# A change to a kernel

A Trainium2 kernel in Tile. Each change is traced through the code before it is run; then its result is given, and at the end why.

## The inputs

From the reference program:

~~~python
D_MODEL = 1024
BATCH = 1
SEQ = 1024
DEPTH = 2
CHUNK = 64
EPS = 1e-6
GMLP_BLOCK = 128
A_HEADS = 4
A_WIDTH = D_MODEL // 2
A_HEAD_DIM = A_WIDTH // A_HEADS
POOL_WINDOWS = (2, 4, 8, 16)
B_GROUPS = len(POOL_WINDOWS)
B_WIDTH = D_MODEL // 2
B_GROUP_DIM = B_WIDTH // B_GROUPS
AB_IN_WIDTH = 2 * A_WIDTH + B_WIDTH
AB_OUT_WIDTH = A_WIDTH + B_WIDTH
RWKV_HEAD_DIM = 64
RWKV_HEADS = D_MODEL // RWKV_HEAD_DIM
DECAY_RANK = max(32, round(1.8 * D_MODEL ** 0.5 / 32) * 32)
AAA_RANK = max(32, round(1.8 * D_MODEL ** 0.5 / 32) * 32)
MV_RANK = max(32, round(1.3 * D_MODEL ** 0.5 / 32) * 32)
GATE_RANK = max(32, round(0.6 * D_MODEL ** 0.8 / 32) * 32)
GN_EPS = 64e-5
FFN_HIDDEN = ((8 * D_MODEL // 3 + 255) // 256) * 256
N_EVEN = (DEPTH + 1) // 2
N_ODD = DEPTH // 2
kernel_name = "hybrid_gmlp_pool_rwkv7_stream_encoder"
~~~

The reference program's inputs, by name, type and shape:

~~~text
x: float32 [1, 1024, 1024]
mix_norm: float32 [2, 1024]
ffn_norm: float32 [2, 1024]
final_norm: float32 [1024]
ab_w_in: float32 [1, 1024, 1536]
ab_w_out: float32 [1, 1024, 1024]
sgu_gain: float32 [1, 512]
sgu_w_s: float32 [1, 4, 128, 128]
sgu_bias: float32 [1, 4, 128]
pool_w: float32 [1, 4, 128, 128]
pool_scale: float32 [1, 512]
rwkv_mu: float32 [1, 6, 1024]
rwkv_w_r: float32 [1, 1024, 1024]
rwkv_w_k: float32 [1, 1024, 1024]
rwkv_w_v: float32 [1, 1024, 1024]
rwkv_w_o: float32 [1, 1024, 1024]
rwkv_w0: float32 [1, 1024]
rwkv_w1: float32 [1, 1024, 64]
rwkv_w2: float32 [1, 64, 1024]
rwkv_a0: float32 [1, 1024]
rwkv_a1: float32 [1, 1024, 64]
rwkv_a2: float32 [1, 64, 1024]
rwkv_g1: float32 [1, 1024, 160]
rwkv_g2: float32 [1, 160, 1024]
rwkv_k_k: float32 [1, 1024]
rwkv_k_a: float32 [1, 1024]
rwkv_r_k: float32 [1, 16, 64]
rwkv_ln_w: float32 [1, 1024]
rwkv_ln_b: float32 [1, 1024]
rwkv_v0: float32 [0, 1024]
rwkv_v1: float32 [0, 1024, 32]
rwkv_v2: float32 [0, 32, 1024]
ffn_w_gate: float32 [2, 1024, 2816]
ffn_w_up: float32 [2, 1024, 2816]
ffn_w_down: float32 [2, 2816, 1024]
~~~

## The kernel

This version passes the check below. Parts that the changes do not touch are left out, as marked.

~~~python
import math
from contextlib import ExitStack
import concourse.bass as bass
import concourse.tile as tile
from concourse import mybir
from concourse.masks import make_identity
from concourse._compat import with_exitstack
F32 = mybir.dt.float32
F32R = mybir.dt.float32r
AF = mybir.ActivationFunctionType
ALU = mybir.AluOpType
PSUM = bass.MemoryType.PSUM
DRAM = bass.MemoryType.DRAM
P = 128
D = 1024
T = 1024
KT = D // P
HT = 512
# ... lines 19 to 31 left out
LATER = (4, 5, 6, 7, 8, 9, 10)
# ... lines 33 to 41 left out
):
    nc = tc.nc
    act, dve, pool, pe, sp = nc.scalar, nc.vector, nc.gpsimd, nc.tensor, nc.sync
# ... lines 45 to 49 left out
        def tile(self, shape, dt, **kw):
            n = math.prod(shape[1:])
            if n % 64 == 0:
                return self.pl.tile(shape, dt, **kw)
            t = self.pl.tile([shape[0], n + -n % 64], dt, **kw)[:, :n]
            if len(shape) == 3:
                t = t.rearrange("p (a b) -> p a b", b=shape[2])
            elif len(shape) == 4:
                t = t.rearrange("p (a b c) -> p a b c", b=shape[2], c=shape[3])
            return t
    def open_pool(**kw):
        es = ExitStack()
        pl = es.enter_context(tc.tile_pool(reuse_waits="tile", **kw))
        return pl if kw["name"].startswith("wp") else Lines(pl), es
# ... lines 64 to 66 left out
    wst = Lines(ctx.enter_context(tc.tile_pool(name="wst", bufs=3, side="left")))
    dram = ctx.enter_context(tc.tile_pool(name="dram", bufs=1, space=DRAM))
# ... lines 69 to 82 left out
    acts, dests, splits, makes = set(), {}, {}, {}
    def push(key, parts, view=lambda t: t, dest=None):
        plan.append((key, parts, view, dest))
    def load_at(i):
# ... lines 87 to 90 left out
        raw = wst.tile([P, D], F32, tag="raw", name="raw")
# ... lines 92 to 96 left out
    def split_at(i):
# ... lines 98 to 102 left out
        key, _, view, dest = plan[i]
# ... lines 104 to 106 left out
        raw = raws[i]
        to = (dest or whl)()
        if to is None:
            return
        hi, lo = to
        splits.get(key[0], lambda i, *t: split(*t))(key[1], view(raw), view(hi), view(lo))
        ready[i] = hi, lo
    def take(key):
        i = pos[0]
        assert plan[i][0] == key, (plan[i][0], key)
        pos[0] += 1
        split_at(i)
        load_at(i + 1)
        if i + 1 in raws:
            load_at(i + 2)
        split_at(i + 1)
        return ready.pop(i)
    def split(src, hi, lo, eng=None):
        act.activation(hi, src, AF.Copy)
        (eng or dve).tensor_tensor(out=lo, in0=src, in1=hi.bitcast(F32), op=ALU.subtract)
    rows = [slice(0, 64), slice(64, 128)]
    def stack(los):
        def go(n, src, dst, _):
            act.activation(dst, src, AF.Copy)
            r = los[n]
            dve.tensor_tensor(out=dst[r], in0=src[r], in1=dst[r].bitcast(F32), op=ALU.subtract)
# ... lines 133 to 139 left out
    def colblk(w, m, n=P):
        return [(
            lambda raw: raw.rearrange("p (k m) -> p k m", m=P)[:, :, :n],
            w[:, m : m + n].rearrange("(k p) m -> p k m", p=P),
        )]
# ... lines 145 to 165 left out
        for gi, g in enumerate(groups):
# ... lines 167 to 204 left out
    def push_proj(h, nxt=None):
# ... lines 206 to 221 left out
    def push_act(key, src, n=HT):
        acts.add(key)
        for i in range(4):
            yield push((key, i), [(lambda raw: raw.rearrange("p (k t) -> p k t", k=2)[:, :, :n], src[:, 2 * i : 2 * i + 2, :n])],
                 lambda t: t.rearrange("p (k t) -> p k t", k=2)[:, :, :n], dest=lambda i=i: dests[key](i))
# ... lines 227 to 232 left out
    while D0A[-1][-1] < 21:
        f = D0A[-1][-1] + 1
        D0A.append(list(range(f, f + 2 + len(D0A) % 2)))
# ... lines 236 to 238 left out
    hm_d = [dram.tile([P, KT, HT], F32, name=f"hm_d{h}") for h in range(2)]
    hid_d = [dram.tile([P, 22, 2, HT], F32, name=f"hid_d{h}") for h in range(2)]
    wa_d = [dram.tile([P, D], F32, name=f"wa_d{n}") for n in range(2)]
    y_d = [dram.tile([P, KT, HT], F32, name=f"y_d{h}") for h in range(2)]
    h_d = {(h, i): dram.tile([P, KT, HT], F32, name=f"h_d{h}{i}") for h in range(2) for i in range(2)}
    n_d = [dram.tile([P, KT, HT], F32, name=f"n_d{h}") for h in range(2)]
    def push_beside(h, events):
        for i, e in enumerate(events):
# ... lines 247 to 251 left out
    def push_o(h):
        w = rwkv_w_o[0].rearrange("(q a r d) m -> a r d q m", a=2, r=2, d=64)
        return [
            lambda m=m: push(("o", h, m), [
                (lambda raw, a=a, r=r: raw.rearrange("p (q r m) -> p q r m", r=2, m=P)[a * 64 : a * 64 + 64, :, r, :],
# ... lines 257 to 262 left out
    def push_pair(l, i, n, j):
        return colblk((ffn_w_gate, ffn_w_up)[n][l], (2 * i + j) * P)
    FRONT = [(i, 2 * i + j, n, False) for i in PLAIN for j in range(2) for n in range(2)]
    FRONT += [(i, 2 * i, n, True) for i, n in mats(FIRST)]
    for i, f, n, _ in FRONT:
        push(("first", f, n), push_pair(0, i, n, f % 2))
    for i, n in mats(PORDER):
        for j in range(2):
            push((f"full{j}", i, n), push_pair(0, i, n, j))
    def push_d(l, h, groups):
        for g in groups:
            for f in g:
                push(("d", l, h, f), rowblk(ffn_w_down[l], f * P), dest=lambda f=f: dests.get((h, f), lambda: None)())
# ... lines 276 to 281 left out
        e()
    push_d(0, 1, D0B[1])
    o_first = push_o(0)
    o_first[0]()
    push_beside(1, [lambda: None] + o_first[1:] + push_f(1, 0, G1A[0]))
    push_proj(1, ("n1", n_d[1]))
    hid1_d = [dram.tile([P, 22, 2, HT], F32, name=f"hid1_d{h}") for h in range(2)]
    hs_d = [dram.tile([P, KT, HT], F32, name=f"hs_d{h}") for h in range(2)]
    nb_d = dram.tile([P, KT, HT], F32, name="nb_d")
# ... lines 291 to 297 stand in the diff
            next(between, None)
            next(between, None)
    for e in ffn_events(TAIL, True):
        if e == ("d", TAIL[-1]):
            push_units(UNITS[:AHEAD_IN])
        if e[0] != "d":
            push_ffn_event(1, 0, *e)
    push_units(UNITS[AHEAD_IN : AHEAD_IN + 2])
    for go in push_o(1):
        go()
    push_units(UNITS[AHEAD_IN + 2 :])
    for f in range(2 * LATER[0]):
        for kind in "gu":
            push_ffn_event(1, 1, kind, f)
    makes["Full0"] = lambda i: None
# ... lines 313 to 321 stand in the diff
    xlp, xlp_es = open_pool(name="xl0", bufs=1, side="left")
    actp, actp_es = open_pool(name="act0", bufs=1, side="left")
    hb_pool, hb_es = open_pool(name="hb", bufs=1, side="left")
    ha_pool, ha_es = open_pool(name="ha", bufs=1, side="left")
    hB = hb_pool.tile([P, KT, HT], F32, name="hB")
    hA = ha_pool.tile([P, KT, HT], F32, name="hA")
    H = [hA, hB]
    psum = {}
    def open_psum(name, tags):
        es = ExitStack()
        pl = es.enter_context(tc.tile_pool(name=name, bufs=1, space=PSUM, reuse_waits="tile"))
# ... lines 333 to 337 left out
    def mmt():
        return pst("mm")
    def auxt():
        return pst("aux")
    FULL = {"mm": ("mm", 8)}
    DENSE = {"mm": ("mm", 5), "aux": ("aux", 3)}
    MIXED = {"mm": ("mm", 3), "aux": ("sm", 4), "sm": ("sm", 4)}
    PROJ = {"mm": ("mm", 3), "aux": ("aux", 4), "bo": ("bo", 1)}
    ps_es = open_psum("psd0", DENSE)
    def hsl(h):
        return slice(h * HT, (h + 1) * HT)
    newest = [None]
    def mm3(o, whi, wlo, xhi, xlo, first, last):
        pe.matmul(o, whi, xhi, start=first, stop=False)
        pe.matmul(o, whi, xlo, start=False, stop=False)
        newest[0] = pe.matmul(o, wlo, xhi, start=False, stop=last).ins
    def rsqrt(t):
        pool.tensor_tensor(out=t, in0=t, in1=mhalf[:, : t.shape[1]], op=ALU.pow)
    def norm_sums(h):
        acc = nt.tile([P, HT], F32, tag="nacc", bufs=1, name="nacc")
        act.activation(acc, H[h][:, 0, :], AF.Square)
        for k in range(1, KT):
            sq = nt.tile([P, HT], F32, tag="nsq", bufs=2, name="nsq")
            act.activation(sq, H[h][:, k, :], AF.Square)
            dve.tensor_tensor(out=acc, in0=acc, in1=sq, op=ALU.add)
        return acc
    def running_sums(h):
        acc = []
        def add(m):
            if not acc:
                acc.append(nt.tile([P, HT], F32, tag="nacc", bufs=1, name="nacc"))
            sq = nt.tile([P, HT], F32, tag="nsq", bufs=2, name="nsq") if m else acc[0]
            act.activation(sq, H[h][:, m, :], AF.Square)
# ... lines 371 to 380 left out
    def norm_rows(ms, scale=1.0):
        rs = ns.tile([P, 4], F32, tag="nrs", bufs=2, name="nrs")
        dve.tensor_scalar(out=rs, in0=ms, scalar1=scale, scalar2=EPS, op0=ALU.mult, op1=ALU.add)
        rsqrt(rs)
        dg = nt.tile([P, 4, P], F32, tag="nsq", bufs=2, name="ndg")
# ... lines 386 to 394 left out
        return [(pool_[i] if type(pool_) is tuple else pool_).tile([P, KT, n], F32R, tag=t, name=t) for i, t in enumerate(("ahi", "alo"))]
    def norm_split(h, c0, pool_, spill=None, b=None, extra=None):
        if b is None:
            b = norm_scale(h)
        hi, lo = act_tiles(pool_)
# ... lines 400 to 411 left out
        dests[key] = lambda i: [t[:, 2 * i : 2 * i + 2, :].rearrange("p k t -> p (k t)") for t in tiles]
# ... lines 413 to 417 left out
    def dense_steps(o, whi, wlo, xhi, xlo):
        wh, wl = v3(whi), v3(wlo)
# ... lines 420 to 424 left out
        for _ in dense_steps(*args):
            pass
    def residual(m, h, o):
        dve.tensor_tensor(out=H[h][:, m, :], in0=H[h][:, m, :], in1=o, op=ALU.add)
# ... lines 429 to 488 left out
        hn.append(norm_split(h, C_MIX, (xlp, actp)[h], b=norm_rows(xss[:, h * 4 : h * 4 + 4], 1.0 / D)))
# ... lines 490 to 509 left out
            sq = nt.tile([P, HT], F32, tag="nsq", bufs=2, name="vsq")
# ... lines 511 to 555 left out
    for m in ORD_Z:
# ... lines 557 to 559 left out
        prev = None
        for h in range(2):
# ... lines 562 to 575 left out
            prev = zp
# ... lines 577 to 588 left out
            dve.scalar_tensor_tensor(
                out=zq, in0=s[:, 16:], scalar=1.0 / win, in1=zp[:, 16:], op0=ALU.mult, op1=ALU.subtract,
            )
            pooled.append((g, zq))
    for m in range(4):
        whi, wlo = take(("in", m))
        for h in range(2):
            o = mmt()
# ... lines 597 to 603 left out
    for h in range(2):
        hi, lo = act_tiles((xlp, actp)[h])
        ys.append((hi, lo))
        for k in (4, 5, 6, 7, 0, 1, 2, 3):
            src = zt[k - 4, h] if k >= 4 else mx[:, k, hsl(h)]
            act.activation(hi[:, k, :], src, AF.Copy)
            dve.tensor_tensor(out=lo[:, k, :], in0=src, in1=hi[:, k, :].bitcast(F32), op=ALU.subtract)
    KORD = (4, 5, 6, 7, 0, 1, 2, 3)
    def out_steps(w, xs, h, m, kord, after=None):
        wh, wl = v3(w[0]), v3(w[1])
        o = mmt()
        for i, k in enumerate(kord):
            mm3(o, wh[:, k, :], wl[:, k, :], xs[0][:, k, :], xs[1][:, k, :], i == 0, i == KT - 1)
            if i % FINE == FINE - 1 and i < KT - 1:
                yield FINE / KT
        residual(m, h, o)
        if after is not None:
            after(m)
        yield FINE / KT
    for h in range(2):
        acc, add = running_sums(h)
        def after(m):
            sp.dma_start(hm_d[h][:, m, :], H[h][:, m, :])
            add(m)
        for m in range(KT):
            for _ in out_steps(take(("out", h, m)), ys[h], h, m, KORD, after):
                pass
        if h == 0:
            hnA = norm_split(0, C_FFN, xlp, b=norm_bcast(acc[0]))
    l0_es.close()
    ha_es.close()
    def quarter(o, w, x, start):
        wh, wl = v3(w[0]), v3(w[1])
        for k in range(4):
            st = start and k == 0
            pe.matmul(o, wh[:, k, :], x[0][:, k, :], start=st, stop=False, skip_group_check=True)
            pe.matmul(o, wh[:, k, :], x[1][:, k, :], start=False, stop=False, skip_group_check=True)
            pe.matmul(o, wl[:, k, :], x[0][:, k, :], start=False, stop=k == 3, skip_group_check=True)
# ... lines 642 to 648 stand in the diff
    def first_steps(blocks, hn, fp, key="first", to=hid_d, lean=False, between=iter(())):
        b11, b21 = (parts_of(hn, slice(k, k + 4)) for k in (0, 4))
        sg, prev = {}, []
        def small_(tag):
            return fp.tile([P, HT], F32, tag="sg" if lean else tag, bufs=2, name=tag)
        def second(i, f, n, w, o):
            quarter(o, parts_of(w, HI), b21, False)
            if n == 0:
                sg[f] = small_("t2")
                act.activation(sg[f], o, AF.Silu)
            else:
# ... lines 660 to 665 stand in the diff
                        sp.dma_start(to[0][:, f, j], ts[j].bitcast(F32))
                else:
                    save_hidden(fp, 0, f, s, to)
        for i, f, n, kept in blocks:
            w = take((key, f if key == "first" else i, n))
            o = mmt()
            quarter(o, parts_of(w, LO), b11, True)
            if kept:
                t = small_("t1")
                act.activation(t, o, AF.Copy)
                sp.dma_start(p1_d[:, 2 * i + n, :], t)
            next(between, None)
            yield 0.5
            if prev:
                second(*prev.pop())
                yield 0.5
            next(between, None)
            prev.append((i, f, n, w, o))
        second(*prev.pop())
        yield 0.5
    def full_steps(blocks, kept, x, fp, wp, key="full", to=hid_d, pair_of=None):
# ... lines 687 to 693 stand in the diff
            dve.tensor_tensor(out=s2, in0=s1, in1=a11, op=sub)
            b = whl()
            split(s2, *parts_of(b, HI))
            split(s1, *parts_of(b, LO))
            d = parts_of(whl(), LO) if pair_of else [wp.tile([P, HT], F32R, tag=t, bufs=1, name=t) for t in ("s3hi", "s3lo")]
            split(s3, *d)
            dve.tensor_tensor(out=s4, in0=a12, in1=s2, op=sub)
            c = pair_of(i) if pair_of else [wp.tile([P, D], F32R, tag=t, bufs=2, name=t) for t in ("chi", "clo")]
            split(a22, *parts_of(c, LO))
            split(s4, *parts_of(c, HI))
            return b, c, d
        def weights0(i):
            if plan[i][0][1] in kept:
                return None
            w = whl()
# ... lines 709 to 714 stand in the diff
        def finish(i, n, j, s, psum=None):
            if n == 0:
                act.activation(s, s if psum is None else psum, AF.Silu)
                gates[i, j] = s
            else:
                dve.tensor_tensor(out=s, in0=gates.pop((i, j)), in1=s if psum is None else psum, op=ALU.mult)
                save_hidden(fp, j % 2, 2 * i + j // 2, s, to)
        for i, n in blocks:
            k = i in kept
            a = mmt()
            w = take((key + "0", i, n))
            if not k:
                quarter(a, parts_of(w, LO), x["b11"], True)
                t1 = tile_("t1")
                act.activation(t1, a, AF.Copy)
                yield 0.5
                o = mmt()
                quarter(o, parts_of(w, HI), x["b21"], True)
                dve.tensor_tensor(out=t1, in0=t1, in1=o, op=ALU.add)
                finish(i, n, 0, t1)
                yield 0.5
            b, c, d = take((key + "1", i, n))
            quarter(a, parts_of(b, HI), x["t2"], k)
            yield 0.5
            if prev:
                prev[0]()
                yield 0.5
            if k:
                t1 = tile_("t1")
                sp.dma_start(t1, p1_d[:, 2 * i + n, :])
            def now(t, k=k, a=a, t1=t1):
                if k:
                    dve.tensor_tensor(out=t, in0=t1, in1=a, op=ALU.add)
                else:
                    act.activation(t, a, AF.Copy)
            u2, u3 = tile_("t2"), tile_("t3")
            now(u2)
            o = mmt()
            quarter(o, parts_of(b, LO), x["t1"], True)
            yield 0.5
            if prev:
                prev[1]()
                yield 0.5
            quarter(a, d, x["t3"], False)
# ... lines 759 to 762 left out
            def last(i=i, n=n, k=k, a=a, t1=t1, c=c, now=now):
                quarter(a, parts_of(c, LO), x["t4"], False)
                if k:
                    now(t1)
                    finish(i, n, 2, t1)
                else:
                    finish(i, n, 2, tile_("t4"), a)
            def last2(i=i, n=n, o=o, u2=u2, c=c):
                quarter(o, parts_of(c, HI), x["b22"], False)
                dve.tensor_tensor(out=u2, in0=u2, in1=o, op=ALU.add)
                finish(i, n, 1, u2)
            prev = last, last2
        for go in prev:
            go()
            yield 0.5
    def down_steps(h, groups, wslot, hslot, ahead=True, after=None, between=iter(()), at={}, first={}, loaded=None):
        held, loaded = {}, [] if loaded is None else loaded
# ... lines 780 to 790 left out
        def steps():
            for gi, g in enumerate(groups):
                load(g)
                wd = {f: take(("d", 0, h, f)) for f in g}
# ... lines 795 to 798 left out
                for m in range(KT):
                    o = mmt()
                    ms = slice(m * P, (m + 1) * P)
# ... lines 802 to 813 left out
    def slots_of(fp, nw, nh):
        return (
            lambda f: (fp.tile([P, D], F32R, tag="dhi", bufs=nw, name="dhi"), fp.tile([P, D], F32R, tag="dlo", bufs=nw, name="dlo")),
            lambda f: fp.tile([P, 2, HT], F32R, tag="hd", bufs=nh, name="hd"),
        )
    def ffn(l, h, hn, fp, groups=GROUPS, last=False, nd=3, after=None, between=iter(()), early=False, then={}):
        dests["d"] = lambda: (fp.tile([P, D], F32R, tag="wdhi", bufs=nd, name="wdhi"),
                              fp.tile([P, D], F32R, tag="wdlo", bufs=nd, name="wdlo"))
        sg, hid, turned, wd = {}, {}, [], {}
        for kind, f in ffn_events(groups, early):
# ... lines 824 to 837 left out
            elif kind == "u":
# ... lines 839 to 843 left out
                hi = fp.tile([P, HT], F32R, tag="hidhi", bufs=nd, name="hidhi")
                lo = fp.tile([P, HT], F32R, tag="hidlo", bufs=nd, name="hidlo")
# ... lines 846 to 852 left out
            else:
# ... lines 854 to 859 left out
                for m in range(KT):
                    o = mmt()
                    ms = slice(m * P, (m + 1) * P)
# ... lines 863 to 868 left out
    def beside(h, gen, weights, parts, at=()):
        side, lowrank, gate = parts
        at = {} if not at else dict([at])
# ... lines 872 to 898 left out
    def exhaust(gen):
        for _ in gen:
            pass
# ... lines 902 to 907 left out
    def drive(dense_gen, side_gen=None, ratio=1.0, over=None):
        due, left = 0.0, side_gen is not None
        def step():
            with tc.high_priority(offset=AHEAD):
                return next(side_gen, None)
        for weight in dense_gen:
            due += ratio * weight
            while left and due > 0.0:
                cost = step()
                if cost is None:
                    left = False
                    if over is not None:
                        over.append(True)
                else:
                    due -= cost
        while left:
            left = step() is not None
# ... lines 925 to 938 left out
    def dense2(o, whi, wlo, xs, n=P, between=()):
        wh, wl = v3(whi), v3(wlo)
# ... lines 941 to 946 left out
    def scale_wa1():
        raw = [wst.tile([P, D], F32, tag="raw", name="wa1") for _ in range(2)]
# ... lines 949 to 971 left out
    def project_gate(h, hn1, kp, xlp, ring):
# ... lines 973 to 981 left out
        def lowrank():
# ... lines 983 to 989 left out
            t = nt.tile([P, HT], F32, tag="nsq", bufs=2, name="low")
            act.activation(t[0:64], o[0:64], AF.Tanh)
            act.activation(t[64:128], o[64:128], AF.Copy)
            lo = tile_of("twlo")
            for n, tag in enumerate(("tw", "ta")):
                hi = tile_of(tag)
# ... lines 996 to 999 left out
        xs = []
# ... lines 1001 to 1005 left out
                t = nt.tile([P, HT], F32, tag="nsq", bufs=2, name="gt")
# ... lines 1007 to 1022 left out
    def mix_steps(hn1, i, res, tiles, kp):
        def low(k, t, hi, lo):
            dve.tensor_tensor(out=lo, in0=t, in1=hi.bitcast(F32), op=ALU.subtract)
        prev = None
        for k in range(KT):
# ... lines 1028 to 1033 left out
            hi, lo = tiles(k)
# ... lines 1035 to 1037 left out
            prev = k, t, hi, lo
# ... lines 1039 to 1045 left out
        def tmp(tag, bufs=1, shape=None, dt=F32):
# ... lines 1047 to 1057 left out
        g2b, _ = take(("g2b", 0, h))
# ... lines 1059 to 1072 left out
        twa, low = (keep["tw"], keep["ta"]), (twlo, talo)
# ... lines 1074 to 1081 left out
        prev = None
# ... lines 1083 to 1127 left out
                t = nt.tile([P, HT], F32, tag="nsq", bufs=2, name="n2")[:32, :P]
# ... lines 1129 to 1223 left out
        xs = []
# ... lines 1225 to 1265 left out
    def invert(h, p0, iat, tmp):
# ... lines 1267 to 1283 left out
        to = xi0_d[h][p0 : p0 + 4].rearrange("p r q i x -> (p r) q i x")
# ... lines 1285 to 1287 left out
        to = xi_d[h][p0 : p0 + 4].rearrange("p r c q i x -> (p r c) q i x")
# ... lines 1289 to 1300 left out
    def recur(h, wp, stream, ratio, end):
        def wt(tag, bufs, shape):
            if tag in late_used:
                return late_used.pop(tag)
            return wp.tile(shape, F32, tag=tag, bufs=bufs, name=tag)
# ... lines 1306 to 1314 left out
        S, Q, last = [wt("S", 2, [P, 8, 64])], {}, []
# ... lines 1316 to 1345 left out
        def gram(c, q):
            ar, bk, _, gt, _ = C[c]
# ... lines 1348 to 1382 left out
        def below2(c, w1):
            XT = C[c][4]
# ... lines 1385 to 1398 left out
        def own(c, S0):
            ar, _, uv, gt, _ = C[c]
# ... lines 1401 to 1405 left out
            Q = wt("Q", 1, [P, 8, 64])
# ... lines 1407 to 1409 left out
        def burst(c, bkt, w1, own0=None):
            ar, _, uv, gt, XT = C[c]
# ... lines 1412 to 1414 left out
            Q = own(c, S0) if own0 is None else own0
# ... lines 1416 to 1482 left out
        turned, chain, pieces, open_ = [], [None], [], [0]
# ... lines 1484 to 1488 left out
        def post(jj):
# ... lines 1490 to 1536 left out
            def turn_out():
                for q in range(2):
# ... lines 1539 to 1546 left out
                    for i in range(4):
                        m = q * 4 + i
                        g, to = (t.rearrange("p (c t) -> p c t", c=2) for t in (gch[:, m, :], end(m) if jj == 3 else gch[:, m, :]))
# ... lines 1550 to 1565 left out
        last.append(newest[0])
# ... lines 1567 to 1572 left out
        if h == 0:
# ... lines 1574 to 1579 left out
            last.append(newest[0])
        w1 = below(0)
        yield 2.0
        for c in range(8):
# ... lines 1584 to 1587 left out
            bkt, w1 = yield from burst(c, bkt, w1, None if c else own0)
            if c < 7 or not h:
                yield BURST
        for _ in pieces[0]:
            yield 0.3
        if h:
            yield 3.4 * ratio
            last.append(newest[0])
        turned.pop()()
        yield 1.0
    early_o = {}
    def ends_of(pool_, tag):
        def end(m):
            if m % 4 == 0:
                end.tiles.append(pool_.tile([P, 4, P], F32, tag=tag, bufs=2, name="yend"))
# ... lines 1603 to 1605 left out
    def split_end(ys, ends):
        with tc.high_priority(offset=AHEAD):
            for q, t in enumerate(ends):
                split(t, *(y[:, 4 * q : 4 * q + 4, HT - P :] for y in ys))
    def split_y(yl, ys):
        for q in range(4):
            qs = slice(2 * q, 2 * q + 2)
            split(yl[:, qs, :], *(t[:, qs, : HT - P] for t in ys))
            yield
    def with_first():
        early_o[0] = take(("o", 0, 0))
        yield from split_y(yl, ys)
        split_end(ys, end_a.tiles)
    def out_proj(h, ys, after=None):
        for m in range(KT):
# ... lines 1621 to 1634 stand in the diff
                js = slice(j * P, (j + 1) * P)
                (xh, xl), (wh, wl) = hid[fs[i]], wd[fs[i]]
                for q in range(2):
                    if i == 0:
                        os_[j, q] = mmt()
                    o, qs = os_[j, q], slice(q * HT, (q + 1) * HT)
                    pe.matmul(o, xh[:, js], wh[:, qs], start=i == 0, stop=False)
                    pe.matmul(o, xh[:, js], wl[:, qs], start=False, stop=False)
                    pe.matmul(o, xl[:, js], wh[:, qs], start=False, stop=i == 1)
            products(0, 0)
            products(1, 0)
            for j in range(4):
# ... lines 1647 to 1652 stand in the diff
                    qs = slice(q * HT, (q + 1) * HT)
                    dve.tensor_tensor(out=t[:, qs], in0=t[:, qs], in1=os_[j, q], op=ALU.add)
# ... lines 1655 to 1661 stand in the diff
                rsqrt(r)
                act.activation(u, u, AF.Copy, scale=r)
                dve.scalar_tensor_tensor(
                    out=t[:, q0], in0=t[:, q0], scalar=r, in1=fgb[:, q0], op0=ALU.mult, op1=ALU.mult
                )
                rs = slice((h * 4 + j) * P, (h * 4 + j + 1) * P)
                act.dma_start(out[rs, q1], u)
                sp.dma_start(out[rs, q0], t[:, q0])
        yield 2.0
    def reload(pool_, h, src):
        H[h] = pool_.tile([P, KT, HT], F32, tag="h", name="h")
        sp.dma_start(H[h], src)
    def in_pieces(pool_, h, src):
        H[h] = pool_.tile([P, KT, HT], F32, tag="h", name="h")
        def go():
            for ks in (slice(0, 2), slice(2, KT)):
                i = sp.dma_start(H[h][:, ks, :], src[:, ks, :])
            return i.ins
        return go
    xt, xt_es = open_pool(name="xt", bufs=1, side="right")
    f, f_es = open_pool(name="ffn0", bufs=1, side="right")
    rp, rp_es = open_pool(name="rp", bufs=1, side="left")
    x1 = act_tiles(actp)
    x2 = [xt.tile([P, 12, HT], F32R, tag=t, name=t) for t in ("xhi", "xlo")]
    x = {"b11": parts_of(hnA, slice(0, 4)), "b21": parts_of(hnA, slice(4, 8))}
    x.update(t1=parts_of(x1, slice(0, 4)), b22=parts_of(x1, slice(4, 8)))
    x.update((f"t{2 + i}", parts_of(x2, slice(4 * i, 4 * i + 4))) for i in range(3))
    def combine(bc_):
        sub = ALU.subtract
        def new():
            return rp.tile([P, HT], F32, tag="rt", bufs=3, name="rt")
        def keep(t, to, k):
            split(t, *(y[:, k, :] for y in x[to]))
        for k in range(4):
            b12, b22 = (nt.tile([P, HT], F32, tag="nsq", bufs=2, name="hn") for _ in range(2))
            for m, t in ((k, b12), (k + 4, b22)):
                dve.scalar_tensor_tensor(
                    out=t, in0=H[1][:, m, :], scalar=col(C_FFN + m), in1=bc_, op0=ALU.mult, op1=ALU.mult
                )
                sp.dma_start(n_d[0][:, m, :], t)
            (b11h, b11l), (b21h, b21l) = ([y[:, k, :].bitcast(F32) for y in x[n]] for n in ("b11", "b21"))
            keep(b22, "b22", k)
            yield 1.0
            t1 = new()
            dve.tensor_tensor(out=t1, in0=b12, in1=b11h, op=sub)
            dve.tensor_tensor(out=t1, in0=t1, in1=b11l, op=sub)
            keep(t1, "t1", k)
            yield 1.0
            t2 = new()
            dve.tensor_tensor(out=t2, in0=b22, in1=t1, op=sub)
            keep(t2, "t2", k)
            t3 = new()
            dve.tensor_tensor(out=t3, in0=b22, in1=b12, op=sub)
            keep(t3, "t3", k)
            yield 1.0
            t4 = new()
            dve.tensor_tensor(out=t4, in0=b21h, in1=t2, op=sub)
            dve.tensor_tensor(out=t4, in0=t4, in1=b21l, op=ALU.add)
            keep(t4, "t4", k)
            yield 1.0
    drive(first_steps(FRONT, hnA, f), combine(norm_bcast(acc[0])), 1.6)
    for e in (rp_es, hb_es, ps_es):
        e.close()
    ps_es = open_psum("psf0", FULL)
    wp, wp_es = open_pool(name="wp", bufs=1, side="left")
    low, first = [], {}
# ... lines 1728 to 1737 left out
    dests.update(((0, f), lambda f=f: lw(f)) for f in D0A[0])
    none = nt.tile([P, HT], F32, tag="nsq", bufs=2, name="hn")
# ... lines 1740 to 1755 left out
    ps_es = open_psum("psd0b", DENSE)
    hb_pool, hb_es = open_pool(name="hb0", bufs=1, side="left")
    f, f_es = open_pool(name="ffn0d", bufs=1, side="left")
    ha_pool, ha_es = open_pool(name="ha0", bufs=1, side="left")
    wslot, hslot = slots_of(f, 4, 4)
# ... lines 1761 to 1773 left out
    for h, pl in ((0, ha_pool), (1, hb_pool)):
        H[h] = pl.tile([P, KT, HT], F32, tag="h", name="h")
# ... lines 1776 to 1792 left out
    def early(key, name, es):
        def go():
            es.close()
            a, nxt["a_es"] = open_pool(name=name, bufs=1, side="left")
            nxt["a"], nxt["hn"] = a, open_act(key, a)
        return go
    nxt = {}
    ps_es = open_psum("psp0", PROJ)
# ... lines 1801 to 1804 left out
    ps_es = open_psum("psm0", MIXED)
    yhi, yhi_es = open_pool(name="y0hi", bufs=1, side="left")
    end_a = ends_of(yhi, "yend")
    hb_pool, hb_es = open_pool(name="hb1", bufs=1, side="left")
    wp, wp_es = open_pool(name="wp0", bufs=1, side="left")
    f, f_es = open_pool(name="ffn1", bufs=1, side="right")
    _, hslot = slots_of(f, 0, 2)
# ... lines 1812 to 1815 left out
    side = recur(0, wp, in_pieces(hb_pool, 1, h_d[1, 0]), 6.2, end_a)
# ... lines 1817 to 1835 left out
    ps_es = open_psum("psd1", DENSE)
    hn1 = project_norm(1, np_)
    H[0] = H[1]
    for k in range(0, KT, 2):
        sp.dma_start(H[0][:, k : k + 2, :], h_d[0, 0][:, k : k + 2, :])
    f, f_es = open_pool(name="ffn1b", bufs=1, side="right")
# ... lines 1842 to 1845 left out
        sq = sums if m == 0 else nt.tile([P, HT], F32, tag="nsq", bufs=2, name="nsq")
# ... lines 1847 to 1850 left out
    def blocks():
        yield from out_proj(0, ys, sums_a)
        yield from ffn(1, 0, hnA, f, G1A[0], nd=2, after=spill_a)
    def norm_a(gate):
        got = []
# ... lines 1856 to 1870 left out
    ps_es = open_psum("psp1", PROJ)
# ... lines 1872 to 1875 left out
    ps_es = open_psum("psm1", MIXED)
    wp, wp_es = open_pool(name="wp1", bufs=1, side="left")
    hp, hp_es = open_pool(name="ha2", bufs=1, side="left")
    f, f_es = open_pool(name="ffn2", bufs=1, side="right")
    hnA = nxt["hn"]
    end_b = ends_of(nt, "nsq")
    all_units = [(i, 2 * i, n, True) for i, n in UNITS]
    dense_a = ffn(
        1, 0, hnA, f, TAIL, early=True, after=lambda m: sp.dma_start(hs_d[0][:, m, :], H[0][:, m, :]),
        then={TAIL[-1][-1]: lambda: first_steps(all_units[:AHEAD_IN], hnA, f, "first1", hid1_d, True)},
    )
    drive(dense_a, recur(1, wp, in_pieces(hp, 0, h_d[0, 1]), RATIO, end_b), RATIO)
    for e in (hp_es, wp_es, f_es, ps_es):
        e.close()
    ps_es = open_psum("psd2", DENSE)
    f, f_es = open_pool(name="ffn3", bufs=1, side="right")
    xb, xb_es = open_pool(name="xb", bufs=1, side="left")
    xa, xa_es = open_pool(name="xa", bufs=1, side="left")
    b, b_es = open_pool(name="act3", bufs=1, side="left")
    hb_pool, hb_es = open_pool(name="hb2", bufs=1, side="left")
    reload(hb_pool, 1, h_d[1, 1])
    xb.tile([P, KT, HT], F32R, tag="ahi", name="ahi")
    yl = xb.tile([P, KT, HT], F32R, tag="alo", name="yl").bitcast(F32)[:, :, : HT - P]
    for k in range(0, KT, 4):
        pool.dma_start(yl[:, k : k + 4, :], y_d[1][:, k : k + 4, : HT - P])
    ys = act_tiles(xa)
    got_y = split_y(yl, ys)
    exhaust(first_steps(all_units[AHEAD_IN : AHEAD_IN + 2], hnA, f, "first1", hid1_d, between=got_y))
    exhaust(got_y)
    split_end(ys, end_b.tiles)
    acc, add = running_sums(1)
    def after_b(m):
        sp.dma_start(hs_d[1][:, m, :], H[1][:, m, :])
        add(m)
    exhaust(out_proj(1, ys, after_b))
    x = {n: [b.tile([P, 4, HT], F32R, tag=n + t, name=n + t) for t in ("hi", "lo")] for n in ("b12", "b22")}
    def norm_b(bc_):
        for m in range(KT):
            t = nt.tile([P, HT], F32, tag="nsq", bufs=2, name="hn")
            dve.scalar_tensor_tensor(
                out=t, in0=H[1][:, m, :], scalar=col(C_FFN + 8 + m), in1=bc_, op0=ALU.mult, op1=ALU.mult
            )
            split(t, *(y[:, m % 4, :] for y in x["b12" if m < 4 else "b22"]))
            sp.dma_start(nb_d[:, m, :], t)
            yield 1.0
    drive(first_steps(all_units[AHEAD_IN + 2 :], hnA, f, "first1", hid1_d), norm_b(norm_bcast(acc[0])), 2.0)
    hb_es.close()
    rp, rp_es = open_pool(name="rp1", bufs=1, side="left")
    for pl, ns_ in ((xa, ("t1", "t2")), (xb, ("t3", "t4"))):
        ts = act_tiles(pl)
        x.update((n, parts_of(ts, slice(4 * j, 4 * j + 4))) for j, n in enumerate(ns_))
    def combine1():
# ... lines 1928 to 1931 left out
        def put(name, k, a, b):
            t = rp.tile([P, HT], F32, tag="rt", bufs=4, name="rt")
            dve.tensor_tensor(out=t, in0=a, in1=b, op=ALU.subtract)
            split(t, *(y[:, k, :] for y in x[name]))
            return t
        for k in range(4):
            b12, b11, b22, b21 = (row(src, m) for src, m in ((nb_d, k), (n_d[1], k), (nb_d, k + 4), (n_d[1], k + 4)))
            t1 = put("t1", k, b12, b11)
            yield 1.0
            t2 = put("t2", k, b22, t1)
            yield 1.0
            put("t3", k, b22, b12)
            yield 1.0
# ... lines 1945 to 1951 stand in the diff
                quarter(o, parts_of(w, LO), x["b12"], True)
                yield 0.5
                quarter(o, parts_of(w, HI), x["b22"], False)
                if kind == "g":
                    s = f.tile([P, HT], F32, tag="t2", bufs=2, name="sg")
                    act.activation(s, o, AF.Silu)
                else:
                    dve.tensor_tensor(out=s, in0=s, in1=o, op=ALU.mult)
                    save_hidden(f, 1, fd, s, hid1_d)
                yield 0.5
    drive(plain_b(), combine1(), 1.0)
    for e in (rp_es, f_es, ps_es):
        e.close()
    ps_es = open_psum("psf1", FULL)
    wp, wp_es = open_pool(name="wp2", bufs=1, side="left")
    f, f_es = open_pool(name="ffn4", bufs=1, side="right")
    low = act_tiles(nxt["a"])
# ... lines 1969 to 2032 stand in the diff
    "pool_w", "pool_scale", "rwkv_mu", "rwkv_w_r", "rwkv_w_k", "rwkv_w_v", "rwkv_w_o", "rwkv_w0", "rwkv_w1",
    "rwkv_w2", "rwkv_a0", "rwkv_a1", "rwkv_a2", "rwkv_g1", "rwkv_g2", "rwkv_k_k", "rwkv_k_a", "rwkv_r_k",
    "rwkv_ln_w", "rwkv_ln_b", "ffn_w_gate", "ffn_w_up", "ffn_w_down",
]
_OUTS = [((1, 1024, 1024), "float32")]
def kernel(**inputs):
    import numpy as _np
    import concourse.bacc as _bacc
    import concourse.tile as _tile
    from concourse import mybir as _mybir
    from concourse.bass_utils import run_bass_kernel_spmd as _run
    nc = _bacc.Bacc("TRN2", target_bir_lowering=False, num_devices=1)
    arrays, args = {}, []
    for name in _INS:
        a = _np.ascontiguousarray(inputs[name])
        arrays[f"in_{name}_dram"] = a
        args.append(nc.dram_tensor(f"in_{name}_dram", a.shape, _mybir.dt.from_np(a.dtype), kind="ExternalInput").ap())
    for i, (shape, dtype) in enumerate(_OUTS):
        dt = _mybir.dt.from_np(_np.dtype(dtype))
        args.append(nc.dram_tensor(f"out_{i}_dram", shape, dt, kind="ExternalOutput").ap())
# ... lines 2053 to 2056 left out
~~~

## The check

Each version is built for the chip and then run in the instruction-level simulator with its race detector on. The run must end, and the outputs must be finite and agree with the reference within bounds. A version can fail by a data race, a semaphore race, a deadlock, NaN or inf, wrong values, a read of memory that it has not written, or a refusal by the build. The simulator fills memory that was never written with NaN and refuses most reads of bytes that still belong to an earlier tile. Tile gives a tile its slot at its first write; tiles of one tag take their slots in the order in which the code first writes them, while other ready work may be reordered; a deadlock over slots is found when the kernel is built. The race detector takes semaphore waits and drains, with what follows from them, as order. Queue order serves between TensorE's matmuls and transposes, except in the row-tile case below; on another engine it does not order a compute instruction's write after an earlier compute instruction's read, whatever the distance. It also counts as data races, when nothing orders them, two engines on one PSUM bank and 32-partition quadrant, reads included; two matmuls from different row tiles of one tiling mode into one bank and quadrant; and two Pool instructions in which different Q7 cores both read or both write the same 16 partitions, the cores being counted from each operand's start partition. A wait on an engine's compute instruction covers its earlier compute instructions. Most reads of SBUF or PSUM bytes last written under another tensor's name are refused, padding included.

## Change 1, to the kernel above

~~~diff
--- before.py
+++ after.py
@@ -291,7 +291,10 @@
     p1_d = dram.tile([P, 2 * PAIRS, HT], F32, name="p1_d")
     UNITS = mats(LATER)
     TAIL = groups_to(2, 2 * LATER[0])
-    GD = [[2 * i, 2 * i + 1] for i in LATER[:-1] + tuple(range(LATER[0])) + LATER[-1:]]
+    F4 = 2 * LATER[0]
+    assert F4 == 8
+    EARLY_D, LATE_D, END_D = ([2 * i, 2 * i + 1] for i in (LATER[5], LATER[4], LATER[6]))
+    hf_d = [dram.tile([P, 8, HT], F32, name=f"hf_d{h}") for h in range(2)]
     def push_units(units, between=iter(())):
         for i, n in units:
             push(("first1", i, n), push_pair(1, i, n, 0))
@@ -313,9 +316,21 @@
     for i, n in UNITS:
         for j in range(2):
             push((f"Full{j}", i, n), push_pair(1, i, n, j))
-    for g in GD:
+    def push_down(g):
         for f in g:
             push(("D", f), rowblk(ffn_w_down[1], f * P), dest=lambda f=f: dests.get(("D", f), lambda: None)())
+    push_down(EARLY_D)
+    for f in range(0, F4, 4):
+        for i in range(4):
+            push(("DB", f, i), [(
+                lambda raw: raw.rearrange("p (k c) -> p k c", k=4),
+                ffn_w_down[1][f * P : (f + 4) * P, i * 2 * P : (i + 1) * 2 * P].rearrange("(k p) c -> p k c", p=P),
+            )])
+    for i in range(4):
+        for j in range(2):
+            push((f"Dn{j}", i), colblk(ffn_w_down[1][F4 * P : (F4 + 8) * P], (2 * i + j) * P))
+    push_down(LATE_D)
+    push_down(END_D)
     ns = ctx.enter_context(tc.tile_pool(name="ns", bufs=1, side="right"))
     ns.tile([P, 40], F32, name="rest")
     nt = Lines(ctx.enter_context(tc.tile_pool(name="nt", bufs=1, side="left")))
@@ -642,7 +657,13 @@
     def parts_of(t, *cols):
         return [x[(slice(None), *cols)] for x in t]
     LO, HI = slice(0, HT), slice(HT, D)
+    def keep_hidden(h, f, s, to):
+        if to is hid1_d and F4 <= f < F4 + 8:
+            sp.dma_start(hf_d[h][:, f - F4], s)
     def save_hidden(fp, h, f, s, to=hid_d):
+        keep_hidden(h, f, s, to)
+        if to is hid1_d and h and F4 <= f < F4 + 4:
+            return
         t = fp.tile([P, 2, HT], F32R, tag="hid", bufs=2, name="hid")
         split(s, t[:, 0, :], t[:, 1, :])
         sp.dma_start(to[h][:, f], t.bitcast(F32))
@@ -660,6 +681,7 @@
                 s = sg.pop(f)
                 dve.tensor_tensor(out=s, in0=s, in1=o, op=ALU.mult)
                 if lean:
+                    keep_hidden(0, f, s, to)
                     ts = [fp.tile([P, HT], F32R, tag=t, bufs=3, name=t) for t in ("hidhi", "hidlo")]
                     split(s, *ts)
                     for j in range(2):
@@ -687,7 +709,7 @@
         sub = ALU.subtract
         def weights(i):
             (a11, a12), (a21, a22) = ((raws[j][:, LO], raws[j][:, HI]) for j in (i - 1, i))
-            s3 = wp.tile([P, HT], F32, tag="s3", bufs=1, name="s3")
+            s3 = wp.tile([P, HT], F32, tag="s3" if wp is not nt else "nsq", bufs=1 if wp is not nt else 2, name="s3")
             dve.tensor_tensor(out=s3, in0=a11, in1=a21, op=sub)
             s1, s2, s4 = a21, a11, a12
             dve.tensor_tensor(out=s1, in0=a21, in1=a22, op=ALU.add)
@@ -709,6 +731,8 @@
             split(raws[i], *w)
             return w
         makes[key + "0"], makes[key + "1"] = weights0, weights
+        if blocks is None:
+            return
         gates, prev = {}, None
         def tile_(tag):
             return fp.tile([P, HT], F32, tag=tag, bufs=2, name=tag)
@@ -1621,14 +1645,14 @@
             w = early_o.pop(h) if m == 0 and h in early_o else take(("o", h, m))
             yield from out_steps(w, ys, h, m, range(KT), after)
     def turn(h, j):
-        t = fin_pool.tile([P, D], F32, tag="turn", bufs=8, name="turn")
+        t = turn_tiles.pop(0)
         for q in range(2):
             o = auxt()
             for jj in range(4):
                 pe.transpose(o[:, jj * P : (jj + 1) * P], H[h][:, q * 4 + jj, j * P : (j + 1) * P], ident)
             act.activation(t[:, q * HT : (q + 1) * HT], o, AF.Copy)
         return t
-    def final_down(h, fs, wd, hid, turned):
+    def final_down(h, fs, wd, hid, turned, spare, turn_next):
         with tc.manual_schedule(engines={mybir.EngineType.PE}):
             os_ = {}
             def products(j, i):
@@ -1647,6 +1671,8 @@
                 if j > 1:
                     products(j, 0)
                 products(j, 1)
+                if j:
+                    turn_next()
                 t = turned[j]
                 ss = ns.tile([P, 2], F32, tag="fss", bufs=4, name="fss")
                 for q in range(2):
@@ -1655,7 +1681,7 @@
                     sq = nt.tile([P, HT], F32, tag="nsq", bufs=2, name="fsq")
                     act.activation(sq, t[:, qs], AF.Square, scale=D**-0.5, accum_out=ss[:, q : q + 1])
                 q0, q1 = slice(0, HT), slice(HT, D)
-                u = fin_pool.tile([P, HT], F32, tag="u", bufs=2, name="u")
+                u = spare[j % 2]
                 pool.tensor_tensor(out=u, in0=t[:, q1], in1=fgb[:, q1], op=ALU.mult)
                 r = ss[:, 0:1]
                 dve.tensor_scalar(out=r, in0=r, scalar1=ss[:, 1:2], scalar2=EPS, op0=ALU.add, op1=ALU.add)
@@ -1945,7 +1971,7 @@
             put("t4", k, b21, t2)
             yield 1.0
     def plain_b():
-        for fd in range(2 * LATER[0]):
+        for fd in range(F4):
             for kind in "gu":
                 w = take((kind, 1, 1, fd))
                 o = mmt()
@@ -1969,64 +1995,154 @@
     H[0] = low[0][:, :, :].bitcast(F32)
     for k in range(0, KT, 4):
         sp.dma_start(H[0][:, k : k + 4, :], hs_d[0][:, k : k + 4, :])
-    held, n_c = {}, [0]
+    H[1] = None
+    n_c = [0]
     cs = [b.tile([P, 4, HT], F32R, tag="b12" + t, name="c" + t) for t in ("hi", "lo")]
     def pair_of(i):
         n_c[0] ^= 2
         return [t[:, n_c[0] : n_c[0] + 2, :].rearrange("p a b -> p (a b)") for t in cs]
-    for fd in GD[0]:
+    for fd in EARLY_D + LATE_D:
         dests["D", fd] = whl
-    def halves_of(gi):
-        return (0, 1) if GD[gi][0] >= 2 * LATER[0] else (1,)
-    def load_hid(gi, slot):
-        for j, fd in enumerate(GD[gi]):
-            for h in halves_of(gi):
-                held[h, fd] = slot() if gi else low[1][:, 4 * h + 2 * j : 4 * h + 2 * j + 2, :]
-                sp.dma_start(held[h, fd].bitcast(F32), hid1_d[h][:, fd])
+    def load_pair(g):
+        for j, fd in enumerate(g):
+            for h in range(2):
+                t = low[1][:, 4 * h + 2 * j : 4 * h + 2 * j + 2, :]
+                held[h, fd] = t[:, 0, :], t[:, 1, :]
+                sp.dma_start(t.bitcast(F32), hid1_d[h][:, fd])
+    def load_four(to, h, f0, n=4, at=0):
+        for j in range(2):
+            sp.dma_start(to[j][:, at : at + n, :].bitcast(F32), hid1_d[h][:, f0 : f0 + n, j])
+    held = {}
     steps = full_steps(UNITS, LATER, x, f, wp, "Full", hid1_d, pair_of)
     for i, _ in enumerate(steps):
         if i == 5 * len(UNITS) - 12:
-            load_hid(0, None)
-    for e in (wp_es, f_es, b_es, xa_es, xb_es, ps_es):
+            load_pair(EARLY_D)
+    for e in (wp_es, f_es, ps_es):
         e.close()
     ps_es = open_psum("psd3", DENSE)
     hb_pool, hb_es = open_pool(name="hb3", bufs=1, side="left")
-    fin_pool, fin_es = open_pool(name="fin", bufs=1, side="left")
-    f, f_es = open_pool(name="ffn5", bufs=1, side="right")
+    xd, xd_es = open_pool(name="xd", bufs=1, side="left")
     reload(hb_pool, 1, hs_d[1])
-    fgb = fin_pool.tile([P, D], F32, name="fgb")
+    x["b11"] = parts_of([low[1], low[1]], slice(0, 4))[:1] + parts_of([low[1]], slice(4, 8))
+    x["b21"] = [xd.tile([P, 4, HT], F32R, tag=t, name="d" + t) for t in ("hi", "lo")]
+    for f0, n in ((0, "b21"), (4, "b22")):
+        load_four(x[n], 1, f0)
+    for _ in full_steps(None, (), x, None, nt, "Dn", None, pair_of):
+        pass
+    def pair_downs(g, after=None):
+        wd = {fd: take(("D", fd)) for fd in g}
+        for h in range(2):
+            for m in range(KT):
+                o = mmt()
+                ms = slice(m * P, (m + 1) * P)
+                for i, fd in enumerate(g):
+                    mm3(o, wd[fd][0][:, ms], wd[fd][1][:, ms], *held[h, fd], i == 0, i == 1)
+                residual(m, h, o)
+                if after is not None:
+                    after(h, m)
+                yield 0.25
+    def four_downs(f0, xs):
+        for i in range(4):
+            wh, wl = (t.rearrange("p (k c) -> p k c", k=4) for t in take(("DB", f0, i)))
+            for j in range(2):
+                js = slice(j * P, (j + 1) * P)
+                o = mmt()
+                for k in range(4):
+                    mm3(o, wh[:, k, js], wl[:, k, js], xs[0][:, k, :], xs[1][:, k, :], k == 0, k == 3)
+                residual(2 * i + j, 1, o)
+                yield 0.5
+    def early_downs():
+        yield from pair_downs(EARLY_D)
+        load_four(x["b11"], 0, F4)
+        yield from four_downs(0, x["b21"])
+        load_four(x["b21"], 0, F4 + 4)
+        yield from four_downs(4, x["b22"])
+        load_four(x["b22"], 1, F4 + 4)
+    def combine2():
+        def put(name, k, a, b):
+            t = nt.tile([P, HT], F32, tag="nsq", bufs=2, name="ht")
+            dve.tensor_tensor(out=t, in0=a, in1=b, op=ALU.subtract)
+            split(t, *(y[:, k, :] for y in x[name]))
+            return t
+        def rows_of(k):
+            ts = [c[:, 2 * (k % 2) + q, :].bitcast(F32) for c in cs for q in range(2)]
+            for t, (h, kk) in zip(ts, ((1, k), (0, k), (1, k + 4), (0, k + 4))):
+                sp.dma_start(t, hf_d[h][:, kk])
+            return ts
+        got = [rows_of(0)]
+        for k in range(4):
+            b12, b11, b22, b21 = got.pop()
+            if k < 3:
+                got.append(rows_of(k + 1))
+            t1 = put("t1", k, b12, b11)
+            yield 1.0
+            t2 = put("t2", k, b22, t1)
+            yield 1.0
+            put("t4", k, b21, t2)
+            yield 1.0
+            put("t3", k, b22, b12)
+            yield 1.0
+    def eight_downs():
+        prev = None
+        for i in range(4):
+            a = mmt()
+            w = take(("Dn0", i))
+            quarter(a, parts_of(w, LO), x["b11"], True)
+            residual(2 * i, 0, a)
+            o = mmt()
+            quarter(o, parts_of(w, HI), x["b21"], True)
+            residual(2 * i, 0, o)
+            if i == 3:
+                load_pair(LATE_D)
+                for h in range(2):
+                    load_four(x["b21"], h, END_D[0], 2, 2 * h)
+            b_, c, d = take(("Dn1", i))
+            quarter(a, parts_of(b_, HI), x["t2"], False)
+            residual(2 * i, 1, a)
+            if prev:
+                prev[0]()
+            o = mmt()
+            quarter(o, parts_of(b_, LO), x["t1"], True)
+            if prev:
+                prev[1]()
+            quarter(a, d, x["t3"], False)
+            residual(2 * i + 1, 1, a)
+            residual(2 * i + 1, 1, o)
+            def last(i=i, a=a, c=c):
+                quarter(a, parts_of(c, LO), x["t4"], False)
+                residual(2 * i + 1, 0, a)
+            def last2(i=i, o=o, c=c):
+                quarter(o, parts_of(c, HI), x["b22"], False)
+                residual(2 * i, 1, o)
+            prev = last, last2
+        for go in prev:
+            go()
+    drive(early_downs(), combine2(), 2.0)
+    eight_downs()
+    turn_tiles = []
+    for t in ("ahi", "alo"):
+        t = xa.tile([P, KT, HT], F32, tag=t, name="turn")
+        turn_tiles.extend(t[:, 2 * j : 2 * j + 2, :].rearrange("p a b -> p (a b)") for j in range(4))
+    tw, tf = xb.tile([P, KT, HT], F32R, tag="ahi", name="wend"), xb.tile([P, KT, HT], F32, tag="alo", name="fend")
+    for j, fd in enumerate(END_D):
+        dests["D", fd] = lambda j=j: [tw[:, 4 * j + 2 * i : 4 * j + 2 * i + 2, :].rearrange("p a b -> p (a b)") for i in range(2)]
+    fgb = tf[:, 0:2, :].rearrange("p a b -> p (a b)")
+    spare = [tf[:, 2 + j, :] for j in range(2)]
     act.dma_start(fgb, final_norm.partition_broadcast(P))
-    wslot, _ = slots_of(f, 4, 4)
-    hslot = lambda: f.tile([P, 2, HT], F32R, tag="hd", bufs=8, name="hd")
-    for g in GD[1:]:
-        for fd in g:
-            dests["D", fd] = lambda fd=fd: wslot(fd)
-    def last_downs():
-        turned, wd = {0: [], 1: []}, {}
-        for gi, g in enumerate(GD):
-            for fd in g:
-                wd[fd] = take(("D", fd))
-            if gi + 1 < len(GD):
-                load_hid(gi + 1, hslot)
-            if gi + 1 == len(GD):
-                break
-            for h in halves_of(gi):
-                for m in range(KT):
-                    o = mmt()
-                    ms = slice(m * P, (m + 1) * P)
-                    for i, fd in enumerate(g):
-                        hd = held[h, fd]
-                        mm3(o, wd[fd][0][:, ms], wd[fd][1][:, ms], hd[:, 0, :], hd[:, 1, :], i == 0, i == 1)
-                    residual(m, h, o)
-                    if gi == len(GD) - 2 and m % 2:
-                        turned[0].append(turn(0, m // 2))
-        for h in range(2):
-            hid = {fd: (held[h, fd][:, 0, :], held[h, fd][:, 1, :]) for fd in g}
+    turned = {0: [], 1: []}
+    def turn_a(h, m):
+        if h and m % 2:
+            turned[0].append(turn(0, m // 2))
+    exhaust(pair_downs(LATE_D, turn_a))
+    wd = {fd: take(("D", fd)) for fd in END_D}
+    for h in range(2):
+        hid = {fd: tuple(t[:, 2 * h + j, :] for t in x["b21"]) for j, fd in enumerate(END_D)}
+        def turn_next(h=h):
             if h == 0:
-                turned[1].extend(turn(1, j) for j in range(4))
-            yield from final_down(h, g, wd, hid, turned[h])
-    exhaust(last_downs())
-    for e in (fin_es, hb_es, nxt["a_es"], f_es, ps_es):
+                for j in range(len(turned[1]), min(4, len(turned[1]) + 2)):
+                    turned[1].append(turn(1, j))
+        exhaust(final_down(h, END_D, wd, hid, turned[h], spare, turn_next))
+    for e in (xd_es, hb_es, b_es, xa_es, xb_es, nxt["a_es"], ps_es):
         e.close()
 _INS = [
     "x", "mix_norm", "ffn_norm", "final_norm", "ab_w_in", "ab_w_out", "sgu_gain", "sgu_w_s", "sgu_bias",
~~~

### Trace

1. The hunks in order.
 - Plan head: `GD` goes. `F4` = 8, `EARLY_D`, `LATE_D`, `END_D` and the DRAM tiles `hf_d` come in.
 - Plan tail: D pushes are split into `push_down(EARLY_D)`, eight `DB` entries, eight `Dn0`/`Dn1` entries, LATE, END.
 - `keep_hidden` and `save_hidden`: an extra store to `hf_d`, and no `hid1_d` store for h=1, f 8..11.
 - `first_steps` lean branch: a `keep_hidden` call.
 - `full_steps`: `s3` may use tag "nsq" of `nt`; an early return when `blocks is None`.
 - `turn`, `final_down`: tiles from `turn_tiles` and `spare`; `turn_next`.
 - `plain_b`: range renamed.
 - Tail: pools `xa`, `xb`, `b` stay open; `low[1]`, `x["b21"]`, `x["b22"]` and `cs` are reused; new down-projection routines.

2. Indices. `LATER = (4, 5, 6, 7, 8, 9, 10)`, so `LATER[5]` is 9, `LATER[4]` is 8 and `LATER[6]` is 10. Hence EARLY_D = [18, 19], LATE_D = [16, 17], END_D = [20, 21]. Blocks 8..15 go to `Dn`, and h=1 blocks 0..7 go to `DB`. Together these cover what the old `GD` covered: h=1 all 22 blocks, h=0 blocks 8..21.

3. Plan order against the takes: 18, 19; DB(0,0..3); DB(4,0..3); Dn0/Dn1 for i = 0..3; 16, 17; 20, 21. The code takes them in that order. The prefetch `split_at(i + 1)` at `take(("D", 17))` needs the dest of 20, and `dests["D", fd]` for END_D is set before `exhaust(pair_downs(LATE_D, turn_a))`. `makes["Dn0"]` is set by running `full_steps(None, ...)`, before any take of the tail, so `weights0` is in place when DB(4,3) prefetches Dn0. Closed.

4. Hidden storage. `finish` calls `save_hidden(fp, j % 2, 2 * i + j // 2, s, to)`: j=1 is h=1, f=2i; j=2 is h=0, f=2i+1; j=3 is h=1, f=2i+1. The j=0 piece comes from `first_steps`, which calls `keep_hidden` in both branches. For i = 4..7 every `hf_d[h][:, 0..7]` is written. The skipped h=1 blocks 8..11 are read only through `hf_d`, as b12 in `rows_of`; `load_four(x["b22"], 1, F4 + 4)` reads 12..15, which are stored. Closed.

5. Is the Winograd algebra intact? `combine2` forms t1 = b12-b11, t2 = b22-t1, t4 = b21-t2, t3 = b22-b12, the same four as `combine`. In `weights`, a11/a12 are the two k halves of column block 2i and a21/a22 those of 2i+1, since `colblk` lays k out as 8 groups of 128 columns and LO is k 0..3. `eight_downs` adds a11·b11 and a12·b21 to (2i, h0), and the shared bank `a` to the other three at the points where `full_steps` reads it. Closed.

6. When is the early pair loaded? `if i == 5 * len(UNITS) - 12: load_pair(EARLY_D)`. `UNITS = mats(LATER)` gives two matrices per i, 14 units, so the trigger is step 58. `load_pair` does `sp.dma_start(t.bitcast(F32), hid1_d[h][:, fd])` for fd 18 and 19, both h. Before the change, the same trigger loaded `GD[0]` = [8, 9], the first units.

7. The steps by hand. Every unit is in `LATER`, so k is true and the `not k` yields are skipped. Unit 0 yields after `quarter(a, parts_of(b, HI), x["t2"], k)`, after `quarter(o, ... x["t1"], True)`, and after the t3 quarter (that last yield falls in lines 759 to 762, left out). Each later unit also yields after `prev[0]()` and `prev[1]()`: five. Unit 0 holds steps 0..2, unit 1 steps 3..7, unit u steps 5u-2..5u+2. Unit 13 ends at 67, and the two closing `go()` yields make 70 = 5·14. The left-out yield is cross-checked by the constant: without it the total would be 56 and step 58 would never come, so the passing code would have no loaded hidden.

8. Step 58 is then the first yield of unit 12, after its first quarter and before its `prev[0]()`. At that point unit 11's `last` and `last2` have not been issued. The body of `mats` is left out; gate tiles live in tags of two buffers, so gate and up of one i must be adjacent, and in the order of `LATER` units 10 and 11 are i = 9, with unit 11 its up matrix.

9. What does unit 11 write late? `last` calls `finish(i, n, 2, t1)`, which saves h=0, f=19. `last2` calls `finish(i, n, 1, u2)`, which saves h=1, f=18. These stores are issued at steps 59 and 61. `load_pair(EARLY_D)` is issued in the loop body at step 58, ahead of both.

10. Could something else have written those columns? `hid1_d` is a DRAM tile with one buffer. `plain_b` writes h=1, f 0..7; `first_steps` writes h=0, even f only. Nothing printed writes `hid1_d[1][:, 18]` or `hid1_d[0][:, 19]` before step 58. Tile derives dependencies from access history in program order, so the later stores become writes after reads: the load is kept ahead of them, not behind. No schedule mends this.

11. Had the pair been [16, 17], its up matrix would be unit 9, whose closing pieces run in unit 10 at steps 49 and 51, before 58. So the trigger suits `LATER[4]`, and not `LATER[5]`.

12. Other reuse, briefly. `low[1]` is overwritten by `load_four(x["b11"], 0, F4)` after the EARLY products. It is overwritten again by `load_pair(LATE_D)` at i == 3, after the last `x["b11"]` quarter; `x["b21"]` likewise gets END_D after its last quarter. `cs` rows serve `combine2` before Dn1 0 is made, because that prefetch happens inside `take(("Dn0", 0))`, after `drive`. In "nsq" with two buffers, t1 is done when t4 needs its slot. These close.

13. `turn_tiles` and `spare` are taken in `xa` and `xb` after `eight_downs` has issued the last reads of t1..t4. Eight turn tiles serve two h of four. `turn_next` runs at j = 1 and 2 and gives four turns for h=1. These close as well.

14. Forecast: the one fault found is the load of EARLY_D at step 58, which reads `hid1_d[1][:, 18]` and `hid1_d[0][:, 19]` before any write to them. It holds on every schedule, given the natural order of `mats`. The bytes are never-written DRAM, so the first failure should be the read itself; NaN through `pair_downs` would be the later symptom.

Verdict before the run: it reads memory that it has not written, or goes out of bounds (chance of passing: 7 in 100).

### Result

The version produced NaN or inf.

~~~text
NonfiniteError: hid1_d1_90 has 131072 nan elements, 100%
~~~

## Trying a fix

Step 10 of the trace found this fault. The message's `hid1_d1_90` is `hid1_d[1]`, and 131072 = 128 · 2 · 512 is one column read by `load_pair`, likely f=18. The load must follow every closing piece, so it moves behind the loop, independent of unit order.

~~~diff
--- before.py
+++ after.py
@@ -2015,7 +2015,6 @@
     held = {}
     steps = full_steps(UNITS, LATER, x, f, wp, "Full", hid1_d, pair_of)
-    for i, _ in enumerate(steps):
-        if i == 5 * len(UNITS) - 12:
-            load_pair(EARLY_D)
+    exhaust(steps)
+    load_pair(EARLY_D)
     for e in (wp_es, f_es, ps_es):
         e.close()
~~~

Once the generator is exhausted, all stores of f 18 and 19 for both halves precede the load in program order, so Tile makes the load wait for them. `low[1]` is still filled before `pair_downs(EARLY_D)` and before `x["b11"]` reuses it. No tile or space is added. The remaining risk is a fault that the NaN hid in the new tail: reuse of `cs` and `low[1]`, slots of "nsq", or a Pool or PSUM race. Chance of passing: 77 in 100.

The patched version passed the check.

The run confirms the move behind the loop; the patched version was not run on a chip. It cures the fault. "The load must follow every closing piece" is too wide: of the closing pieces only unit 11's `last` and `last2` store what this load reads. Given up is the load's early place beside units 12 and 13; by the trace's count, which rests on left-out lines, a trigger at step 62, `5 * len(UNITS) - 8`, would keep part of it; that was not run.

## Why change 1 failed

The rule comes from Tile's order of dependencies: a load of a DRAM block must follow that block's stores in program order, or the stores become later writes that wait for the load. Before the change the same trigger loaded blocks 8 and 9, made by units 0 and 1 and long stored. A chip would read DRAM contents that this kernel had not yet written, so it too is harmed.

The trace in hindsight. Steps 7 to 9 decided it, and their count holds. Step 13 is false where it says "`turn_next` runs at j = 1 and 2": `if j:` calls it at 1, 2 and 3, the third call finding an empty range, so the four turns stand. Steps 7 and 8 rested on left-out lines (a yield in lines 759 to 762, the body of `mats`). The failing result agrees with both, and the patched version, which needs neither, passed, as steps 12 and 13 on the other reuse led one to expect. Step 14 was right that the first failure would be the read itself. The verdict named the right fault, but the check reported it as NaN and not as a read of unwritten memory.

To carry over. When a change picks another block for a load fired at a fixed step of a software-pipelined generator, find which `finish` stores, deferred or not, come after that step and check that none of them writes the block being loaded.
